# A change to a kernel

A Trainium2 kernel in raw Bass. Each change is traced through the code before it is run; then its result is given, and at the end why.

## The inputs

From the reference program:

~~~python
D_MODEL = 1024
BATCH = 1
SEQ = 512
DEPTH = 2
DEC_BATCH = 1
DEC_SEQ = 64
PAST_LEN = 256
CHUNK = 64
WINDOW = 128
WIN_CHUNKS = WINDOW // CHUNK
HEAD_DIM = 64
N_Q_HEADS = 8
N_KV_HEADS = 2
Q_PER_KV = N_Q_HEADS // N_KV_HEADS
ATT_WIDTH = N_Q_HEADS * HEAD_DIM
KV_WIDTH = N_KV_HEADS * HEAD_DIM
ROPE_THETA = 10000.0
GM_GROUPS = 4
GM_CH = 128
GM_WIDTH = GM_GROUPS * GM_CH
GM_CHUNK = 128
D_MIX = ATT_WIDTH + GM_WIDTH
D_IN = ATT_WIDTH + 2 * KV_WIDTH + 2 * GM_WIDTH
N_EXPERTS = 16
N_EXPERT_GROUPS = 4
EXPERTS_PER_GROUP = N_EXPERTS // N_EXPERT_GROUPS
TOP_K = 2
D_EXPERT = 512
ALPHA = (2 * DEPTH) ** 0.25
BETA = (8 * DEPTH) ** -0.25
LN_EPS = 1e-5
NEG_INF = -1e30
kernel_name = "hymba_swa_sink_gmlp_grouped_moe_stream_step"
_drawn_inputs = setup_inputs
def setup_inputs(seed: int = 0) -> dict:
    key = jax.random.key(seed)
    ks = jax.random.split(key, 24)
    f32 = jnp.float32
    n = lambda k, s: jax.random.normal(k, s, f32)
    cache_len = min(WINDOW, PAST_LEN)
    col_scale = jnp.concatenate([
        jnp.ones((ATT_WIDTH + KV_WIDTH,), f32), jnp.full((KV_WIDTH,), BETA, f32),
        jnp.full((GM_WIDTH,), BETA, f32), jnp.ones((GM_WIDTH,), f32)])
    return {
        "x_prompt": n(ks[0], (BATCH, SEQ, D_MODEL)),
        "x_sample": n(ks[1], (DEC_BATCH, DEC_SEQ, D_MODEL)),
        "cache_k": n(ks[2], (DEPTH, DEC_BATCH, cache_len, N_KV_HEADS, HEAD_DIM)),
        "cache_v": n(ks[3], (DEPTH, DEC_BATCH, cache_len, N_KV_HEADS, HEAD_DIM)),
        "w_in": n(ks[4], (DEPTH, D_MODEL, D_IN)) * (D_MODEL ** -0.5) * col_scale,
        "sinks": 0.5 * n(ks[5], (DEPTH, N_Q_HEADS)),
        "gm_ln_g": 1.0 + 0.02 * n(ks[6], (DEPTH, GM_GROUPS, GM_CH)),
        "gm_ln_b": 0.02 * n(ks[7], (DEPTH, GM_GROUPS, GM_CH)),
        "gm_ws": n(ks[8], (DEPTH, GM_GROUPS, GM_CHUNK, GM_CHUNK)) * (0.5 * GM_CHUNK ** -0.5),
        "gm_bs": 1.0 + 0.1 * n(ks[9], (DEPTH, GM_GROUPS, GM_CHUNK)),
        "out_norm_a": 1.0 + 0.02 * n(ks[10], (DEPTH, ATT_WIDTH)),
        "out_norm_b": 1.0 + 0.02 * n(ks[11], (DEPTH, GM_WIDTH)),
        "w_o": n(ks[12], (DEPTH, D_MIX, D_MODEL)) * (D_MIX ** -0.5) * BETA,
        "ln1_g": 1.0 + 0.02 * n(ks[13], (DEPTH, D_MODEL)),
        "ln1_b": 0.02 * n(ks[14], (DEPTH, D_MODEL)),
        "w_router": n(ks[15], (D_MODEL, N_EXPERTS)) * (D_MODEL ** -0.5),
        "router_bias": 0.01 * n(ks[16], (N_EXPERTS,)),
        "w_gate": n(ks[17], (DEPTH, N_EXPERTS, D_MODEL, D_EXPERT)) * (D_MODEL ** -0.5),
        "w_up": n(ks[18], (DEPTH, N_EXPERTS, D_MODEL, D_EXPERT)) * (D_MODEL ** -0.5) * BETA,
        "w_down": n(ks[19], (DEPTH, N_EXPERTS, D_EXPERT, D_MODEL)) * (D_EXPERT ** -0.5) * BETA,
        "ln2_g": 1.0 + 0.02 * n(ks[20], (DEPTH, D_MODEL)),
        "ln2_b": 0.02 * n(ks[21], (DEPTH, D_MODEL)),
    }
def setup_inputs(seed=0):
    import zlib
    import numpy as np
    out = dict(_drawn_inputs(seed))
    spreads = {}
    factors = {'sinks': 8.0, 'gm_ln_g': 7.362, 'gm_ln_b': 7.668, 'out_norm_a': 5.17, 'out_norm_b': 11.878}
    for name, (base, spread) in spreads.items():
        noise = np.random.default_rng([zlib.crc32(name.encode()), seed]).standard_normal(out[name].shape)
        drawn = base * np.exp(spread * noise) if base else spread * noise
        out[name] = __import__('jax').numpy.asarray(drawn.astype(out[name].dtype))
    for name, factor in factors.items():
        out[name] = (out[name] * factor).astype(out[name].dtype)
    return out
~~~

## The kernel

This version passes the check below. Parts that the changes do not touch are left out, as marked.

~~~python
from contextlib import ExitStack
import numpy as np
import concourse.bass as bass
from concourse import mybir
F32 = mybir.dt.float32
F32R = mybir.dt.float32r
I32 = mybir.dt.int32
BF16 = mybir.dt.bfloat16
U32 = mybir.dt.uint32
ALU = mybir.AluOpType
ACT = mybir.ActivationFunctionType
AX = mybir.AxisListType.X
P = 128
D = 1024
KT_N = D // P
SEQ, DEC, PAST = 512, 64, 256
DEPTH = 2
NT = 5
ROWS = NT * P
HALF = 512
NE = 16
NG = 4
# ... lines 23 to 28 left out
BIG = 1e30
SCALE = 64 ** -0.5
OOB = 1 << 20
UNITS_PROJ = 8
UNITS_WO = 4
EXPERT_UNITS = 6
# ... lines 35 to 41 stand in the diff
SO_MOE = UNITS_PROJ + UNITS_WO
SO_BODY = SO_MOE + 4
SO_LAST = SO_BODY + BODIES * BODY_UNITS
OVB = NE * (BLOCKS - 1)
def fill_plan():
    count = dict.fromkeys("ABCDEFGH", 0)
    at = {}
    def fill(name, bank):
        at[name] = (bank, count[bank], 0)
        count[bank] += 1
    for t in range(NT):
        for h in range(2):
            fill(("xt", t, h), "EF"[h])
# ... lines 55 to 61 left out
    for t in range(NT + 3):
# ... lines 63 to 72 left out
        if t == NT + 1:
            fill("sums", "H")
# ... lines 75 to 93 left out
        at[name] = (bank, count[bank], 2)
        count[bank] += NE
    return at, count
def build(nc, x_prompt, x_sample, cache_k, cache_v, w_in, sinks, gm_ln_g, gm_ln_b, gm_ws, gm_bs,
# ... lines 98 to 102 left out
    with ctx:
        def sb(name, shape, dt=F32):
            return ctx.enter_context(nc.sbuf_tensor(name, shape, dt))
        def sem(name):
            return ctx.enter_context(nc.semaphore(name))
        def over(base, name, shape, dt=F32, at=0):
            return nc.alloc_sbuf_tensor_at(name, shape, dt, offset=base + at)
# ... lines 110 to 113 left out
        base_t = nc.sbuf_base
        arena_t = sb("arena_t", [P, 2 * KT_N * ROWS])
        base_m = nc.sbuf_base
        arena_m = sb("arena_m", [P, NT * (3 * HALF + 256)])
        table = sb("table", [P, 4, HALF])
# ... lines 119 to 125 left out
        xt_hi = over(base_t, "xt_hi", [P, KT_N, ROWS], F32R)
        xt_lo = over(base_t, "xt_lo", [P, KT_N, ROWS], F32R, 4 * KT_N * ROWS)
        keys_hi = over(base_t, "keys_hi", [P, 7 * P], F32R)
        keys_lo = over(base_t, "keys_lo", [P, 7 * P], F32R, at=3584)
        q_hi = over(base_t, "q_hi", [P, 4, P], F32R, at=7168)
        q_lo = over(base_t, "q_lo", [P, 4, P], F32R, at=9216)
        probs = over(base_t, "probs", [P, 2, 4, 2, 256], at=11264)
        probs_t = over(base_t, "probs_t", [P, 2, 4, P], at=27648)
        mask = over(base_t, "mask", [P, 3, 256], at=31744)
        ws_t = over(base_t, "ws_t", [P, 4, P], at=34816)
        consts = over(base_t, "consts", [P, 3 * P + 46 + 8 * NT])
        x1_t = over(base_t, "x1_t", [P, KT_N, P], at=36864)
        h_hi = over(base_t, "h_hi", [P, 4, 2 * P], F32R)
        h_lo = over(base_t, "h_lo", [P, 4, 2 * P], F32R, at=4096)
        raw_far = over(base_t, "raw_far", [P, RX - RB, 4, HALF], at=8192)
        xe_hi = over(base_t, "xe_hi", [P, KT_N, 2 * P], F32R, at=24576)
        xe_lo = over(base_t, "xe_lo", [P, KT_N, 2 * P], F32R, at=32768)
        before_b = over(base_t, "before_b", [P, P], BF16, at=3584)
        ones_b = over(base_t, "ones_b", [P, P], BF16, at=3840)
        iota_far = over(base_t, "iota_far", [P, P], at=4096)
        pick = over(base_t, "pick", [P, (NT + 1) * NE], BF16, at=4608)
        QB = 4 * NT * HALF
        q = over(base_m, "q", [P, NT, HALF])
        u = over(base_m, "u", [P, NT, HALF], at=QB)
        gv = over(base_m, "gv", [P, NT, HALF], at=2 * QB)
        kv = over(base_m, "kv", [P, NT, 256], at=3 * QB)
        rope_a = over(base_m, "rope_a", [P, HALF], at=QB + 3 * 4 * HALF)
        rope_b = over(base_m, "rope_b", [P, HALF], at=QB + 4 * 4 * HALF)
        mt_hi = over(base_m, "mt_hi", [P, KT_N, P], F32R, at=2 * QB)
        mt_lo = over(base_m, "mt_lo", [P, KT_N, P], F32R, at=2 * QB + 4 * D)
        squares = over(base_m, "squares", [P, HALF], at=2 * QB + 8 * D)
        ln1_shift = over(base_m, "ln1_shift", [P, 2, NT * HALF])[:, :, 0:HALF]
        rows = over(base_m, "rows", [P, 2, D])
# ... lines 159 to 165 stand in the diff
        desc4, valid, invalid = consts[:, c0 + 32:c0 + 36], consts[:, c0 + 36:c0 + 41], consts[:, c0 + 41:c0 + 46]
        parts_f = consts[:, c0 + 46:c0 + 46 + 8 * NT]
        at = [0]
        def sm(*shape):
            n = int(np.prod(shape))
            at[0] += n
# ... lines 172 to 175 left out
        sink, bs, rbias, eps = sm(8), sm(4), sm(NE), sm(1)
# ... lines 177 to 179 left out
        mv, sd, rs = sm(NT, 2), sm(NT), sm(NT)
        sq, rms, rn = sm(NT, 2), sm(NT, 2), sm(NT, 2)
        w12, warm = sm(NT, 2), sm(6)
# ... lines 183 to 190 left out
        sums, col_sums = spare[:, 256:256 + 2 * NE], spare[:, 288:288 + 2 * NE]
        raw_logits, neg_mean = spare[:, 320:320 + NT * NE], spare[:, 400:400 + NT]
        offset, spread_cols = spare[:, 408:408 + NE], spare[:, 424:424 + 4 * NE]
        def rcols(k, n, name):
            return over(base_m, name, [P, n], at=3 * QB + 320 * k)
        score, sel, in_group, sel2, pick1, pick2, rcol = (
            rcols(k, NT * NE, n) for k, n in enumerate(("score", "sel", "in_group", "sel2", "pick1", "pick2", "rcol")))
        group8, best1, group_left, best8, best2, left16 = (
            over(base_m, f"last_{k}", [P, 16], at=3 * QB + 4224 + 64 * k)[:, 0:n] for k, n in enumerate((8, 8, 8, 8, 8, 16)))
        work = over(base_m, "work_wide", [P, 6 * NT * NG], at=3 * QB + 4608)
        r20 = [over(base_m, f"r20_{k}", [P, NT * NG], at=3 * QB + 2880 + 96 * k) for k in range(4)]
        r5 = [over(base_m, f"r5_{k}", [P, NT], at=3 * QB + 3840 + 32 * k) for k in range(7)]
        local = over(base_m, "local", [P, 2 * NT], at=2 * QB + 8 * D)
        first_idx = over(base_m, "first_idx", [P, ON_CHIP], at=2 * QB + 8 * D + 160)
        ranked = over(base_m, "ranked", [P, NT, ON_CHIP], at=2 * QB + 8 * D + 192)
        in_slot = over(base_m, "in_slot", [P, ON_CHIP, NT, P], BF16, at=QB + 4 * HALF)
# ... lines 207 to 212 left out
        x1_dram = nc.dram_tensor("x1_rows", [ROWS, D], F32, kind="Internal").ap()
        y2_dram = nc.dram_tensor("y2_rows", [2 * ROWS, D], F32, kind="Internal").ap()
        slot_dram = nc.dram_tensor("slot_rows", [NSLOT, 2], I32, kind="Internal").ap()
        bank = {b: ctx.enter_context(nc.psum_tensor("bank" + b, [P, HALF], F32)) for b in "ABCDEFGH"}
        filled = {b: sem("filled" + b) for b in "ABCDEFGH"}
        freed = {b: sem("freed" + b) for b in "ABCDEFGH"}
        raw_in = [sem(f"raw_in{i}") for i in range(RX)]
        hi_done = sem("hi_done")
        lo_done = sem("lo_done")
        half_used = sem("half_used")
        x0_in, x1_in, x_in, boot = sem("x0_in"), sem("x1_in"), sem("x_in"), sem("boot")
        go = sem("go")
        held_pool, held_act, held_dve, held_pe, held_sp = (sem("held_" + n) for n in ("pool", "act", "dve", "pe", "sp"))
        x_ready = sem("x_ready")
        layer_in = sem("layer_in")
        ws_in, mask_in, consts_in = sem("ws_in"), sem("mask_in"), sem("consts_in")
        hi_x, hi_m, hi_e, hi_h = sem("hi_x"), sem("hi_m"), sem("hi_e"), sem("hi_h")
        q_done, k_done = sem("q_done"), sem("k_done")
        vn_done = sem("vn_done")
        hi_k, hi_q, tril_done = sem("hi_k"), sem("hi_q"), sem("tril_done")
        top_done, exp_done = sem("top_done"), sem("exp_done")
        norm_done = sem("norm_done")
        kv_out = sem("kv_out")
# ... lines 236 to 246 stand in the diff
        cur_done = sem("cur_done")
# ... lines 248 to 255 stand in the diff
        block = ctx.enter_context(nc.Block())
        HALVES = UNITS // 2
        def nth(name, l, i=0, c=0):
            b, base, stride = FILL[name]
            return l * NFILL[b] + (i * stride if stride else 0) + (base + c + 1)
        def wait_filled(eng, name, l, i=0, c=0):
            eng.wait_ge(filled[FILL[name][0]], nth(name, l, i, c))
        def wait_free(eng, name, l, i=0, c=0):
            eng.wait_ge(freed[FILL[name][0]], nth(name, l, i, c))
        def wait_read(eng, name, l, i=0, c=0):
            eng.wait_ge(freed[FILL[name][0]], nth(name, l, i, c) + 1)
        def bank_of(name):
            return bank[FILL[name][0]]
        def done(ins, name):
# ... lines 270 to 277 stand in the diff
            return 256 if s in (2, 3) else HALF
        def place(s):
            return s % RB if s < SO_MOE else (s - SO_MOE) % RX
        def raw_unit(s):
            m = place(s)
            return raw[:, m, :, :] if m < RB else raw_far[:, m - RB, :, :]
        def raw_count(l, s, i=0):
            small_units, big_units = SO_MOE // RB, NE * EXPERT_UNITS // RX
            if s < SO_MOE:
                return 16 * (l * (small_units + big_units) + s // RB + 1)
            nth_there = (s - SO_MOE) // RX + 1 + i * (BODY_UNITS // RX)
            if place(s) < RB:
                return 16 * (l * (small_units + big_units) + small_units + nth_there)
            return 16 * (l * big_units + nth_there)
        def wait_place(sp, l, s, i=0):
            back = RB if RB <= s < SO_MOE + RB else RX
            sp.wait_ge(lo_done, unit_no(l, s, i) + 1 + RX - back)
        def wait_half(act, l, s, i=0):
            act.wait_ge(half_used, l * HALVES + i * (BODY_UNITS // 2) + (s // 2 + 1))
        def wait_slot(act, l, s):
            if s < RB:
                return
            old = s - RB
# ... lines 301 to 304 left out
        def split_hi(act, l, s, i=0, after=None, c=0):
            act.wait_ge(raw_in[place(s)], raw_count(l, s, i))
            if after == "half":
                wait_half(act, l, s - RB, i)
            elif after is not None:
# ... lines 310 to 313 left out
            act.activation(w_hi[:, s % RB, :, 0:n], raw_unit(s)[:, :, 0:n], ACT.Copy).then_inc(hi_done, 1)
        def split_lo(dve, l, s, i=0):
            dve.wait_ge(hi_done, unit_no(l, s, i) + 1)
            n = width(s)
            dve.tensor_tensor(w_lo[:, s % RB, :, 0:n], raw_unit(s)[:, :, 0:n],
                              w_hi[:, s % RB, :, 0:n].bitcast(F32), ALU.subtract).then_inc(lo_done, 1)
        def wait_unit(pe, l, s, i=0):
            pe.wait_ge(lo_done, unit_no(l, s, i) + 1 + RX)
        def hi_out(act, name, l, dst, s, i=0, c=0):
            wait_filled(act, name, l, i, c)
            act.activation(dst, bank_of(name)[:, :].rearrange("p (k n) -> p k n", k=4), ACT.Copy).then_inc(s, 1)
        def lo_out(dve, name, l, lo, hi, s, value, i=0):
            dve.wait_ge(s, value)
            read(dve.tensor_tensor(lo, bank_of(name)[:, :].rearrange("p (k n) -> p k n", k=4), hi.bitcast(F32),
                                   ALU.subtract), name)
# ... lines 329 to 339 stand in the diff
                        body(e, b, ran0 + e * (BLOCKS - 1) + b - 1)
# ... lines 341 to 346 stand in the diff
            return past
        @block.sync
        def _(sp):
            def issue(s, dst, src):
                sp.dma_start(dst, src).then_inc(raw_in[place(s)], 16)
            def load(l, s, src, i=0, n=HALF):
# ... lines 353 to 355 left out
                if s == RB:
# ... lines 357 to 362 left out
            def gate_up(l, s, e, i=0):
                for w in (w_gate, w_up):
                    for k in range(2):
                        load_expert(l, s, w[l, e, k * HALF:(k + 1) * HALF, :].rearrange("(t p) n -> p t n", t=4), i)
# ... lines 367 to 372 left out
            past = new_past(sp)
            with sp.Fori(0, DEPTH) as l:
                s = 0
                for c0, n in ((1280, HALF), (HALF, 256), (0, HALF), (768, HALF)):
                    for k in range(2):
                        load(l, s, w_in[l, k * HALF:(k + 1) * HALF, c0:c0 + n], n=n)
# ... lines 379 to 393 left out
                def block_units(e, b, ran):
                    srcs = [w[l, e, k * HALF:(k + 1) * HALF, :] for w in (w_gate, w_up) for k in range(2)]
                    srcs += [w_down[l, e, :, c * HALF:(c + 1) * HALF] for c in range(2)]
                    for n, src in enumerate(srcs):
                        sp.wait_ge(ov_dve, ran * DVE_STEPS + (1, 4, 5, 6, 7, 10)[n])
                        sp.dma_start(raw[:, n % RB, :, :], src.rearrange("(t p) n -> p t n", p=P)).then_inc(ov_unit, 16)
                def units_used(ran):
                    sp.wait_ge(ov_unit, ran * (16 * 6))
                    sp.sem_inc(held_sp, 1)
                    sp.wait_ge(ov_dve, ran * DVE_STEPS)
                    sp.sem_inc(held_sp, 1)
                overflow(sp, l, past, block_units, held_sp, units_used)
            for t in range(NT):
# ... lines 407 to 409 left out
                else:
                    sp.dma_start(y_sample[0], x[0:DEC, 4, :]).then_inc(stores, 16)
            sp.wait_ge(stores, 16 * NT)
        @block.gpsimd
        def _(pool):
            def hold(s, v):
                pool.wait_ge(s, v)
                pool.sem_inc(held_pool, 1)
            pool.memset(eps, EPS).then_inc(go, 1)
            hold(go, 1)
            pool.memset(x[DEC:P, 4, :], 0.0).then_inc(go, 1)
# ... lines 421 to 433 left out
            past = new_past(pool)
            with pool.Fori(0, DEPTH) as l:
# ... lines 436 to 459 left out
                pool.dma_start(gmv_sample[l, 0], gv[0:DEC, 4, :]).then_inc(kv_out, 16)
                pool.dma_start(table[:, 0:2, :], ln1_g[l].rearrange("(a c) -> a c", a=2).partition_broadcast(P)).then_inc(ln1_g_in, 16)
                hold(filled["F"], nth(("mt", 0, 1), l))
                pool.dma_start(ln1_shift, ln1_b[l].rearrange("(a c) -> a c", a=2).partition_broadcast(P)).then_inc(ln1_b_in, 16)
                for t in range(NT):
                    hold(x1_ready, NT * l + t + 1)
                    pool.dma_start(x1_dram[t * P:(t + 1) * P, :], x[:, t, :]).then_inc(x1_out, 16)
                    if t == 0:
# ... lines 468 to 474 left out
                        pool.tensor_scalar(iota_far[:, :], iota, -float(OOB), None, ALU.add).then_inc(tables_done, 1)
                pool.dma_start(table[:, 0:2, :], ln2_g[l].rearrange("(a c) -> a c", a=2).partition_broadcast(P)).then_inc(table2_in, 16)
                pool.dma_start(table[:, 2:4, :], ln2_b[l].rearrange("(a c) -> a c", a=2).partition_broadcast(P)).then_inc(table2_in, 16)
                hold(rows_zero, l + 1)
# ... lines 479 to 483 left out
                def scatter(e):
                    pool.indirect_dma_start(
                        out=y2_dram, out_offset=bass.IndirectOffsetOnAxis(ap=idx[:, e, 0:1].bitcast(U32), axis=0),
                        in_=expert_out[:, e % 2, :], in_offset=None,
                        bounds_check=2 * ROWS - 1, oob_is_err=False).then_inc(out_sent[e % 2], 16)
                hold(x1_out, 16 * NT * (l + 1))
                for e in range(2):
                    hold(cur_done, 3 * l + e + 1)
                    gather(e, cur_src[:, e:e + 1])
                hold(cur_done, 3 * l + 3)
                for e in range(2, ON_CHIP):
                    hold(filled["F"], nth(("xe", 1), l, 0, e - 2))
                    gather(e, cur_src[:, e:e + 1])
                hold(slots_init, 16 * l + 16)
                hold(slot_done, l + 1)
# ... lines 499 to 501 left out
                        in_=ints[:, c, :], in_offset=None, bounds_check=NSLOT - 1, oob_is_err=False) \
                        .then_inc(slots_out, 16)
                hold(slots_out, 16 * 2 * NT * (l + 1))
                pool.dma_start(idx[:, :, :], slot_dram.rearrange("(e s) o -> s e o", e=NE)[0:P, :, :],
                               allow_slow_non_contiguous=True).then_inc(idx_in, 16)
                hold(idx_in, 16 * l + 16)
# ... lines 508 to 521 stand in the diff
                    pool.indirect_dma_start(
                        out=rows[:, 0, :], out_offset=None, in_=x1_dram,
                        in_offset=bass.IndirectOffsetOnAxis(ap=ov_src[:, 0:1].bitcast(U32), axis=0),
                        bounds_check=ROWS - 1, oob_is_err=False).then_inc(ov_rows, 16)
                    hold(ov_act, ran * ACT_STEPS + 11)
                    hold(ov_dve, ran * DVE_STEPS + 12)
                    pool.indirect_dma_start(
                        out=y2_dram, out_offset=bass.IndirectOffsetOnAxis(ap=ov_pair[:, 0:1].bitcast(U32), axis=0),
# ... lines 530 to 536 stand in the diff
            act.wait_ge(go, 1)
            past = new_past(act)
            def rows_hi_x(l, t):
                for h in range(2):
                    hi_out(act, ("xt", t, h), l, t_cols(xt_hi, h, t), hi_x)
            for t in range(NT):
                rows_hi_x(0, t)
                if t == 0:
                    split_hi(act, 0, 0)
                    act.wait_ge(raw_in[1], 16)
                    act.sem_inc(held_act, 1)
                    act.dma_start(x[:, 1, :], x_prompt[0, P:2 * P, :]).then_inc(x1_in, 16)
                    act.dma_start(x[:, 2:4, :], x_prompt[0, 2 * P:SEQ, :].rearrange("(t p) d -> p t d", p=P)).then_inc(x_in, 16)
                    act.dma_start(x[0:DEC, 4, :], x_sample[0]).then_inc(x_in, 16)
# ... lines 551 to 553 left out
            with act.Fori(0, DEPTH) as l:
# ... lines 555 to 563 left out
                act.activation(gm_sd, gm_var[:, :, 1], ACT.Sqrt, bias=eps).then_inc(gm_sd_done, 1)
# ... lines 565 to 571 left out
                act.sem_inc(held_act, 1)
# ... lines 573 to 584 left out
                def exponentials(t):
                    act.wait_ge(top_done, NT * l + t + 1)
                    for h in range(8):
                        act.activation(probs[:, t % 2, h // 2, h % 2, :], probs[:, t % 2, h // 2, h % 2, :], ACT.Exp,
                                       bias=ntop[:, t % 2, h:h + 1], accum_out=den[:, t % 2, h:h + 1]).then_inc(exp_done, 1)
                    act.activation(esink[:, t % 2, :], sink_top[:, t % 2, :], ACT.Exp).then_inc(exp_done, 1)
                def sums_of_squares(t):
                    if t == 0:
                        wait_read(act, ("gm", NT - 1), l)
                        act.sem_inc(held_act, 1)
                        act.wait_ge(kv_out, 80 * l + 80)
                        act.sem_inc(held_act, 1)
                    wait_read(act, ("o", t), l)
                    act.activation(squares[:, :], q[:, t, :], ACT.Square, scale=HALF ** -0.5,
                                   accum_out=sq[:, t, 0:1])
# ... lines 600 to 602 left out
                    act.activation(rms[:, t, :], sq[:, t, :], ACT.Sqrt, bias=eps).then_inc(rms_done, 1)
                def mixed_hi(t):
                    if t:
                        wait_filled(act, ("wo", 1, t - 1), l)
                        act.sem_inc(held_act, 1)
                    for h in range(2):
                        hi_out(act, ("mt", t, h), l, mt_hi[:, 4 * h:4 * h + 4, :], hi_m)
                def root(t):
                    act.wait_ge(var1_done, NT * l + t + 1)
                    act.activation(sd[:, t:t + 1], mv[:, t, 1:2], ACT.Sqrt, bias=eps).then_inc(sd1_done, 1)
# ... lines 613 to 654 left out
                act.sem_inc(held_act, 1)
# ... lines 656 to 665 left out
                act.activation(rows.rearrange("p a (b n) -> p (a b) n", n=P), ident.unsqueeze(1).to_broadcast([P, 2 * KT_N, P]),
                               ACT.Copy, scale=0.0).then_inc(rows_zero, 1)
# ... lines 668 to 678 left out
                def expert_rows_out(i, c):
                    act.wait_ge(out_free[c % 2], l * (NE // 2) + i + (c // 2 + 1))
                    act.sem_inc(held_act, 1)
# ... lines 682 to 713 left out
                act.sem_inc(held_act, 1)
                for t in range(NT):
                    ins = act.activation(x[:, t, :], x[:, t, :], ACT.Copy, scale=ALPHA)
                ins.then_inc(scaled, 1)
                expert_rows_out(0, NE - 1)
                def block_act(e, b, ran):
                    def hi(dst, src, after):
                        act.wait_ge(ov_pe, ran * PE_STEPS + after)
                        act.activation(dst, src, ACT.Copy).then_inc(ov_act, 1)
                    def unit_hi(n):
                        act.wait_ge(ov_unit, 16 * (ran * 6 + n + 1))
                        act.activation(w_hi[:, n % RB, :, :], raw[:, n % RB, :, :], ACT.Copy).then_inc(ov_act, 1)
# ... lines 726 to 729 left out
                    act.wait_ge(ov_pe, ran * PE_STEPS + 3)
# ... lines 731 to 734 left out
                    act.wait_ge(ov_pe, ran * PE_STEPS + 6)
                    act.activation(expert_out[:, 0, 0:HALF], bank["C"][:, :], ACT.Copy).then_inc(ov_act, 1)
                    act.wait_ge(ov_sent, 16 * (ran + 1))
                overflow(act, l, past, block_act, held_act)
                with act.If(l < DEPTH - 1):
                    for s in range(RB):
                        if s % 2:
                            wait_filled(act, "down1", l, 0, NE - 2 + s // 2)
                        else:
                            wait_half(act, l, UNITS - RB + s)
                        split_hi(act, l + 1, s)
                act.activation(warm[:, 0:1], eps, ACT.Sqrt)
                act.wait_ge(out_free[0], (NE // 2) * (l + 1) + 1)
# ... lines 748 to 772 stand in the diff
                    tail(False)
        @block.vector
        def _(dve):
            dve.sem_inc(lo_done, RX)
            past = new_past(dve)
            def heads(ap, n):
                return ap.rearrange("p (h c d) -> p h c d", h=n, c=2)
            def rotate(psum, n, t, dst, name):
# ... lines 781 to 784 left out
                dve.tensor_tensor(a.rearrange("p (h d) -> p h d", h=n), psum.rearrange("p (h d) -> p h d", h=n), cos, ALU.mult)
                src, dst4 = heads(psum, n), heads(b, n)
                dve.tensor_tensor(dst4[:, :, 0, :], src[:, :, 1, :], sin[:, 0, :].unsqueeze(1).to_broadcast([P, n, 32]), ALU.mult)
                last = dve.tensor_tensor(dst4[:, :, 1, :], src[:, :, 0, :], sin[:, 1, :].unsqueeze(1).to_broadcast([P, n, 32]), ALU.mult)
                if name is not None:
# ... lines 790 to 794 left out
                return dve.tensor_tensor(dst, a, b, ALU.add)
            def row_stats(t):
                for h in range(2):
                    dve.bn_stats(stats[:, t % 2, h, :], x[:, t, h * HALF:(h + 1) * HALF])
                dve.drain()
                return dve.bn_aggr(mv[:, t, :], stats[:, t % 2, :, :])
            def rows_lo_x(l, t):
                for h in range(2):
                    lo_out(dve, ("xt", t, h), l, t_cols(xt_lo, h, t), t_cols(xt_hi, h, t), hi_x, 2 * NT * l + (2 * t + h + 1))
# ... lines 804 to 811 left out
            dve.sem_inc(held_dve, 1)
            with dve.Fori(0, DEPTH) as l:
# ... lines 814 to 833 left out
                dve.sem_inc(held_dve, 1)
                for t in range(NT):
# ... lines 836 to 849 left out
                    dve.tensor_tensor(gv[:, t, :], gv[:, t, :], table[:, 1, :], ALU.add).then_inc(vn_done, 1)
# ... lines 851 to 862 left out
                def scores_out(t):
# ... lines 864 to 879 left out
                    dve.tensor_tensor(sink_top[:, t % 2, :], sink, top[:, t % 2, :], ALU.subtract).then_inc(top_done, 1)
# ... lines 881 to 894 left out
                def rms_norm(t):
# ... lines 896 to 898 left out
                    for b, v in enumerate((q, u)):
                        dve.scalar_tensor_tensor(out=v[:, t, :], in0=v[:, t, :], scalar=rn[:, t, b:b + 1],
                                                 in1=table[:, 2 + b, :], op0=ALU.mult, op1=ALU.mult).then_inc(norm_done, 1)
# ... lines 902 to 909 left out
                def centre(t, gain):
                    xt = x[:, t, :].rearrange("p (a c) -> p a c", a=2)
                    dve.scalar_tensor_tensor(out=xt, in0=xt, scalar=mv[:, t, 0:1], in1=gain, op0=ALU.subtract, op1=ALU.mult)
                def spread(t, shift):
                    dve.reciprocal(rs[:, t:t + 1], sd[:, t:t + 1])
                    dve.drain()
                    xt = x[:, t, :].rearrange("p (a c) -> p a c", a=2)
                    return dve.scalar_tensor_tensor(out=xt, in0=xt, scalar=rs[:, t:t + 1], in1=shift, op0=ALU.mult, op1=ALU.add)
                def layer_norm(t):
                    row_stats(t).then_inc(var1_done, 1)
                    dve.drain()
                    if t == 0:
                        dve.wait_ge(ln1_g_in, 16 * l + 16)
                        dve.sem_inc(held_dve, 1)
# ... lines 924 to 928 left out
                    spread(t, ln1_shift).then_inc(x1_ready, 1)
                def gains():
                    wait_filled(dve, "wst", l)
                    dve.sem_inc(held_dve, 1)
# ... lines 933 to 939 left out
                def sums_out():
                    wait_filled(dve, "sums", l)
                    read(dve.tensor_copy(col_sums, bank_of("sums")[:, 0:2 * NE]), "sums")
# ... lines 943 to 959 left out
                dve.sem_inc(held_dve, 1)
# ... lines 961 to 987 left out
                NB = NT - 1
                NC = NB * NE
                def tiles(v, n=NB):
                    return v.rearrange("p (t e) -> p t e", t=n)
                def over_experts(v, n=NB):
                    return v.unsqueeze(2).to_broadcast([P, n, NE])
                def over_tiles(v, n=NB):
                    return v.unsqueeze(1).to_broadcast([P, n, NE])
                row_stats(NB - 1).then_inc(var1_done, 1)
# ... lines 997 to 1000 left out
                spread(NB - 1, ln1_shift).then_inc(x1_ready, 1)
# ... lines 1002 to 1009 left out
                dve.tensor_tensor(logits[:, 0:NC], logits[:, 0:NC], spread_cols, ALU.add).then_inc(logit_done, 1)
                dve.wait_ge(tables_done, l + 1)
                dve.sem_inc(held_dve, 1)
# ... lines 1013 to 1028 left out
                def first_max(dst, src, n, order, tmp, m, nt=NB):
                    s3, d3, t3 = (v.rearrange("p (a b) -> p a b", b=n) for v in (src, dst, tmp))
                    m = m[:, 0:nt]
                    dve.tensor_reduce(m, s3, AX, ALU.max)
                    dve.drain()
                    dve.tensor_tensor(t3, s3, m.unsqueeze(2).to_broadcast([P, nt, n]), ALU.is_equal)
                    dve.drain()
                    dve.tensor_tensor(t3, t3, order.unsqueeze(1).to_broadcast([P, nt, n]), ALU.mult)
                    dve.drain()
                    dve.tensor_reduce(m, t3, AX, ALU.max)
                    dve.drain()
                    dve.tensor_tensor(d3, t3, m.unsqueeze(2).to_broadcast([P, nt, n]), ALU.is_equal)
                    dve.drain()
                ma, s1, s2, ssum, srec, sl1, sl2 = (r[:, :] for r in r5[0:7])
# ... lines 1043 to 1064 left out
                dve.bn_aggr(mv[:, r, :], stats[:, 0, :, :]).then_inc(var1_done, 1)
# ... lines 1066 to 1086 left out
                xt = x[:, r, :].rearrange("p (a c) -> p a c", a=2)
                dve.drain()
                dve.scalar_tensor_tensor(out=xt, in0=xt, scalar=rs[:, r:NT], in1=ln1_shift,
                                         op0=ALU.mult, op1=ALU.add).then_inc(x1_ready, 1)
# ... lines 1091 to 1101 left out
                last_in = in_group[:, r * NE:]
# ... lines 1103 to 1111 left out
                dve.tensor_scalar(pick[:, r * NE:NT * NE], left16, -8 * BIG, valid[:, r:NT], ALU.is_equal, ALU.mult).then_inc(pick_done, 1)
                far = float(OOB)
                wait_filled(dve, "rank", l)
                dve.scalar_tensor_tensor(out=ranked[:, :, :], in0=tiles(pick[:, 0:NT * NE], NT)[:, :, 0:ON_CHIP], scalar=-far,
                                         in1=tiles(bank_of("rank")[:, 0:NT * NE], NT)[:, :, 0:ON_CHIP], op0=ALU.mult, op1=ALU.add)
                dve.drain()
                def slots_of(e):
                    dve.tensor_tensor(in_slot[:, e, :, :], iota_far[:, :].unsqueeze(1).to_broadcast([P, NT, P]),
                                      ranked[:, :, e].unsqueeze(2).to_broadcast([P, NT, P]), ALU.is_equal).then_inc(in_slot_done, 1)
                def sources(e, n):
                    wait_filled(dve, ("index", e), l)
                    read(dve.tensor_reduce(first_idx[:, e:e + n], bank_of(("index", e))[:, 0:4 * n].rearrange("p (e b) -> p e b", e=n),
                                           AX, ALU.add), ("index", e))
                    dve.drain()
                    dve.tensor_scalar(cur_src[:, e:e + n], first_idx[:, e:e + n], far, 0.5, ALU.add, ALU.mult).then_inc(cur_done, 1)
# ... lines 1127 to 1129 left out
                split_lo(dve, l, 12)
# ... lines 1131 to 1134 left out
                def hidden_out(i, c):
                    wait_read(dve, "gate", l, i, c)
                    wait_filled(dve, "up", l, i, c)
                    read(dve.tensor_tensor(hidden[:, c % 2, :], act_gate[:, c % 2, :], bank_of("up")[:, :], ALU.mult), "up")
# ... lines 1139 to 1141 left out
                split_lo(dve, l, 13)
                slots_of(2)
                rows_lo(0, 0)
                slots_of(3)
                split_lo(dve, l, 14)
                split_lo(dve, l, 15)
                sources(2, 2)
# ... lines 1149 to 1158 stand in the diff
                read(dve.tensor_copy(count_max[:, :], ma[:, 0:1]), "rank")
                def picked(dst, src, v):
                    dve.tensor_tensor(work[:, 0:NT * NE], src, v[:, :], ALU.mult)
                    dve.drain()
                    dve.tensor_reduce(dst, work[:, 0:NT * NE].rearrange("p (t e) -> p t e", t=NT), AX, ALU.add)
                    dve.drain()
                picked(sl1, rcol[:, :], pick1)
                picked(sl2, rcol[:, :], pick2)
                for j, sl in enumerate((sl1, sl2)):
                    dve.scalar_tensor_tensor(out=local[:, j::2], in0=invalid, scalar=far, in1=sl, op0=ALU.mult, op1=ALU.add)
# ... lines 1169 to 1171 left out
                split_lo(dve, l, SO_BODY + 2)
                split_lo(dve, l, SO_BODY + 3)
                def round_of(i, c, s):
                    split_lo(dve, l, s + 4, i)
                    split_lo(dve, l, s + 5, i)
                    hidden_lo(i, c - 1)
                    split_lo(dve, l, s + 6, i)
                    hidden_out(i, c)
                    split_lo(dve, l, s + 7, i)
                with dve.Fori(0, BODIES) as i:
                    for c in (1, 2):
# ... lines 1183 to 1185 left out
                        split_lo(dve, l, s + 8, i)
                        split_lo(dve, l, s + 9, i)
                round_of(0, NE - 1, SO_LAST)
                hidden_lo(0, NE - 1)
                picked(s1, score[:, :], pick1)
                picked(s2, score[:, :], pick2)
                dve.tensor_tensor(ssum, s1, s2, ALU.add)
                dve.drain()
                dve.tensor_tensor(ssum, ssum, padding, ALU.add)
                dve.drain()
# ... lines 1196 to 1202 stand in the diff
                        dve.tensor_tensor(dst, src, hi.bitcast(F32), ALU.subtract).then_inc(ov_dve, 1)
                    def unit_lo(n, after):
                        lo(w_lo[:, n % RB, :, :], raw[:, n % RB, :, :], w_hi[:, n % RB, :, :], after)
                    dve.wait_ge(ov_idx, 16 * (ran + 1))
                    dve.tensor_copy(ov_src[:, :], ov_pair[:, 1:2]).then_inc(ov_dve, 1)
                    for h in range(2):
# ... lines 1209 to 1211 left out
                    dve.wait_ge(ov_act, ran * ACT_STEPS + 7)
                    dve.wait_ge(ov_pe, ran * PE_STEPS + 4)
                    dve.tensor_tensor(hidden[:, 0, :], act_gate[:, 0, :], bank["B"][:, :], ALU.mult).then_inc(ov_dve, 1)
                    lo(h_lo[:, :, 0:P], bank["G"][:, :].rearrange("p (k n) -> p k n", k=4), h_hi[:, :, 0:P], 8)
                    for n in (4, 5):
                        unit_lo(n, 5 + n)
# ... lines 1218 to 1254 stand in the diff
                    tail(False)
        @block.tensor
        def _(pe):
            for b in "ABCDEFGH":
                pe.sem_inc(freed[b], 1)
            pe.wait_ge(x0_in, 16 * 2)
# ... lines 1261 to 1266 left out
            def product(name, col, units, n, last=None, a_hi=xt_hi, a_lo=xt_lo, then=None):
                out = bank_of(name)[:, 0:n]
                steps = [(slot, k0 + j, j) for slot, k0 in units for j in range(4)]
                for m, (slot, k, j) in enumerate(steps):
                    for a, w in ((a_hi, w_hi), (a_hi, w_lo), (a_lo, w_hi)):
                        ins = pe.matmul(out, a[:, k, col:col + P], w[:, slot, j, 0:n],
                                        start=(m == 0 and a is a_hi and w is w_hi),
                                        stop=(m == len(steps) - 1 and a is a_lo))
                    if last is not None and m == 3:
                        ins.then_inc(half_used, 1)
                    if then is not None:
# ... lines 1278 to 1292 left out
            def head(l):
                turn_rows(l, 0)
                for t in range(NT):
                    if 2 <= t + 1 < NT:
                        turn_rows(l, t + 1)
                    wait_read(pe, ("xt", t, 1), l)
# ... lines 1299 to 1301 left out
            past = new_past(pe)
# ... lines 1303 to 1305 left out
            with pe.Fori(0, DEPTH) as l:
# ... lines 1307 to 1413 left out
                for t in range(NT + 3):
# ... lines 1415 to 1427 left out
                    if t == NT + 1:
                        wait_free(pe, "sums", l)
# ... lines 1430 to 1445 left out
                pe.wait_ge(tables_done, l + 1)
# ... lines 1447 to 1526 left out
                def block_pe(e, b, ran):
# ... lines 1528 to 1531 left out
                    def three_pass(out, a_hi, a_lo, units, after):
                        pe.wait_ge(ov_dve, ran * DVE_STEPS + after)
# ... lines 1534 to 1539 left out
                    pe.wait_ge(ov_rows, 16 * (ran + 1))
# ... lines 1541 to 1544 left out
                    pe.wait_ge(ov_dve, ran * DVE_STEPS + 8)
# ... lines 1546 to 1610 left out
~~~

## The check

Each version is built for the chip and then run in the instruction-level simulator with its race detector on. The run must end, and the outputs must be finite and agree with the reference within bounds. A version can fail by a data race, a semaphore race, a deadlock, NaN or inf, wrong values, a read of memory that it has not written, or a refusal by the build. The simulator fills memory that was never written with NaN and refuses most reads of bytes that still belong to an earlier tile. The race detector takes semaphore waits and drains, with what follows from them, as order. Queue order serves between TensorE's matmuls and transposes, except in the row-tile case below; on another engine it does not order a compute instruction's write after an earlier compute instruction's read, whatever the distance. It also counts as data races, when nothing orders them, two engines on one PSUM bank and 32-partition quadrant, reads included; two matmuls from different row tiles of one tiling mode into one bank and quadrant; and two Pool instructions in which different Q7 cores both read or both write the same 16 partitions, the cores being counted from each operand's start partition. A wait on an engine's compute instruction covers its earlier compute instructions. Most reads of SBUF or PSUM bytes last written under another tensor's name are refused, padding included.

## Change 1, to the kernel above

~~~diff
--- before.py
+++ after.py
@@ -35,7 +35,6 @@
 BODY_UNITS = 2 * EXPERT_UNITS
 BODIES = (NE - 2) // 2
 UNITS = UNITS_PROJ + UNITS_WO + NE * EXPERT_UNITS
-YB = 4
 ON_CHIP = 4
 RB = 4
 RX = 6
@@ -159,7 +158,9 @@
         expert_out = over(base_m, "expert_out", [P, 2, D], at=QB)
         act_gate = over(base_m, "act_gate", [P, 2, HALF], at=2 * QB)
         hidden = over(base_m, "hidden", [P, 2, HALF], at=2 * QB + 8 * HALF)
-        y_rows = over(base_m, "y_rows", [P, YB, 2, D])
+        y_first = over(base_t, "y_first", [P, NT - 1, D], at=8192)
+        y_first_last = over(base_m, "y_first_last", [P, D])
+        y_second = over(base_m, "y_second", [P, NT, D], at=8 * HALF)
         before, ones, iota = consts[:, 0:P], consts[:, P:2 * P], consts[:, 2 * P:3 * P]
         c0 = 3 * P
         desc16, slot0 = consts[:, c0:c0 + 16], consts[:, c0 + 16:c0 + 32]
@@ -236,11 +237,11 @@
         ln1_g_in, ln1_b_in, table2_in = sem("ln1_g_in"), sem("ln1_b_in"), sem("table2_in")
         gm_var_done, gm_sd_done, rms_done, var1_done, sd1_done = (
             sem(n) for n in ("gm_var_done", "gm_sd_done", "rms_done", "var1_done", "sd1_done"))
-        var2_done, sd2_done = (sem(n) for n in ("var2_done", "sd2_done"))
+        mean_done, square_done, sd2_done = (sem(n) for n in ("mean_done", "square_done", "sd2_done"))
         scaled = sem("scaled")
         x1_ready, x1_out = sem("x1_ready"), sem("x1_out")
         ln1_t_in, gained_done, logit_done = sem("ln1_t_in"), sem("gained_done"), sem("logit_done")
-        tables_done, w12_done = sem("tables_done"), sem("w12_done")
+        tables_done = sem("tables_done")
         score_done, pick_done, slot_done = sem("score_done"), sem("pick_done"), sem("slot_done")
         slots_init, slots_out, idx_in = sem("slots_init"), sem("slots_out"), sem("idx_in")
         in_slot_done, rows_zero = sem("in_slot_done"), sem("rows_zero")
@@ -248,8 +249,8 @@
         rows_in = [sem("rows_in0"), sem("rows_in1")]
         out_sent = [sem("out_sent0"), sem("out_sent1")]
         out_free = [sem("out_free0"), sem("out_free1")]
-        y_in = [sem(f"y_in{i}") for i in range(YB)]
-        y_used = sem("y_used")
+        y_first_in = [sem(f"y_first_in{t}") for t in range(NT)]
+        y_second_in = [sem(f"y_second_in{t}") for t in range(NT)]
         stores = sem("stores")
         ov_pe, ov_act, ov_dve = sem("ov_pe"), sem("ov_act"), sem("ov_dve")
         ov_unit, ov_idx, ov_rows, ov_sent = sem("ov_unit"), sem("ov_idx"), sem("ov_rows"), sem("ov_sent")
@@ -270,8 +271,6 @@
             ins.then_inc(filled[FILL[name][0]], 1)
         def read(ins, name):
             ins.then_inc(freed[FILL[name][0]], 1)
-        def y_count(l, t):
-            return 16 * ((NT + YB - 1 - t % YB) // YB * l + (t // YB + 1))
         def unit_no(l, s, i=0):
             return l * UNITS + s + i * BODY_UNITS
         def width(s):
@@ -329,11 +328,13 @@
         def t_cols(buf, h, c):
             return buf[:, 4 * h:4 * h + 4, c * P:(c + 1) * P]
         PE_STEPS, ACT_STEPS, DVE_STEPS = 7, 11, 12
-        def overflow(eng, l, past, body, apart, close=None):
+        def overflow(eng, l, past, body, apart, close=None, begin=None, otherwise=None):
             eng.wait_ge(slot_done, l + 1)
             eng.sem_inc(apart, 1)
             most = eng.value_load(count_max[0:1, 0:1], min_val=0, max_val=ROWS)
             with eng.If(most > P):
+                if begin is not None:
+                    begin()
                 ran0 = eng.snap(past, min_val=0, max_val=DEPTH * OVB)
                 with eng.Fori(0, NE) as e:
                     with eng.Fori(1, BLOCKS) as b:
@@ -341,6 +342,9 @@
                 if close is not None:
                     close(ran0 + OVB)
                 eng.reg_add(past, past, OVB)
+            if otherwise is not None:
+                with eng.Else():
+                    otherwise()
         def new_past(eng):
             past = eng.alloc_register("past")
             eng.reg_mov(past, 0)
@@ -508,14 +512,28 @@
                 def gather_next(e):
                     hold(filled["F"], nth(("xe", 1), l, 0, e - 2))
                     gather(e, idx[:, e, 1:2])
-                for e in range(NE):
-                    if e + 4 < NE:
-                        gather_next(e + 4)
+                def send(e):
                     for c in range(2):
                         hold(freed["CD"[c]], nth(f"down{c}", l, 0, e) + 1)
                     scatter(e)
                     hold(out_sent[e % 2], 16 * (l * (NE // 2) + e // 2 + 1))
                     pool.sem_inc(out_free[e % 2], 1)
+                for e in range(NE - 1):
+                    if e + 4 < NE:
+                        gather_next(e + 4)
+                    send(e)
+                def first_outputs():
+                    hold(lo_done, RX + UNITS * (l + 1))
+                    for t in range(NT):
+                        n = P if t < 4 else DEC
+                        pool.dma_start(y_first[0:n, t, :] if t < 4 else y_first_last[0:n, :],
+                                       y2_dram[2 * P * t:2 * P * t + 2 * n, :].rearrange("(p j) n -> p j n", j=2)[:, 0, :]) \
+                            .then_inc(y_first_in[t], 16)
+                def outputs_last(ran):
+                    first_outputs()
+                def outputs_early():
+                    first_outputs()
+                    send(NE - 1)
                 def block_rows(e, b, ran):
                     pool.dma_start(ov_pair[:, :], slot_dram[bass.ds(e * CAP + b * P, P), :]).then_inc(ov_idx, 16)
                     hold(ov_dve, ran * DVE_STEPS + 1)
@@ -530,7 +548,7 @@
                         in_=expert_out[:, 0, :], in_offset=None,
                         bounds_check=2 * ROWS - 1, oob_is_err=False).then_inc(ov_sent, 16)
                     hold(ov_sent, 16 * (ran + 1))
-                overflow(pool, l, past, block_rows, held_pool)
+                overflow(pool, l, past, block_rows, held_pool, outputs_last, lambda: send(NE - 1), outputs_early)
             pool.wait_ge(kv_out, 16 * 5 * DEPTH)
         @block.scalar
         def _(act):
@@ -748,25 +766,23 @@
                 act.sem_inc(held_act, 1)
                 act.wait_ge(out_free[1], (NE // 2) * (l + 1) + 1)
                 act.sem_inc(held_act, 1)
-                act.wait_ge(w12_done, l + 1)
-                act.sem_inc(held_act, 1)
-                for t in range(YB):
+                for t in range(NT):
                     n = P if t < 4 else DEC
-                    act.dma_start(y_rows[0:n, t % YB, :, :],
-                                  y2_dram[2 * P * t:2 * P * t + 2 * n, :].rearrange("(p j) n -> p j n", j=2)).then_inc(y_in[t % YB], 16)
+                    act.dma_start(y_second[0:n, t, :], y2_dram[2 * P * t:2 * P * t + 2 * n, :]
+                                  .rearrange("(p j) n -> p j n", j=2)[:, 1, :]).then_inc(y_second_in[t], 16)
                 def tail(more):
                     def spread(t):
-                        act.wait_ge(var2_done, NT * l + t + 1)
-                        act.activation(sd[:, t:t + 1], mv[:, t, 1:2], ACT.Sqrt, bias=eps).then_inc(sd2_done, 1)
+                        act.wait_ge(mean_done, NT * l + t + 1)
+                        act.activation(y_second[:, t, :], x[:, t, :], ACT.Square, bias=mv[:, t, 0:1],
+                                       accum_out=mv[:, t, 1:2]).then_inc(square_done, 1)
+                        act.drain()
+                        act.activation(sd[:, t:t + 1], mv[:, t, 1:2], ACT.Sqrt, scale=1.0 / D, bias=eps).then_inc(sd2_done, 1)
                     spread(0)
-                    act.wait_ge(y_used, NT * l + 1)
-                    act.dma_start(y_rows[0:DEC, 0, :, :],
-                                  y2_dram[8 * P:8 * P + 2 * DEC, :].rearrange("(p j) n -> p j n", j=2)).then_inc(y_in[0], 16)
                     for t in range(NT):
+                        if t + 1 < NT:
+                            spread(t + 1)
                         if more:
                             rows_hi_x(l + 1, t)
-                        if t + 1 < NT:
-                            spread(t + 1)
                 with act.If(l < DEPTH - 1):
                     tail(True)
                 with act.If(l > DEPTH - 2):
@@ -1149,10 +1165,15 @@
                 split_lo(dve, l, SO_BODY)
                 rows_lo(0, 1)
                 split_lo(dve, l, SO_BODY + 1)
-                first_max(pick1[:, r * NE:], last_in, NE, desc16, work[:, 0:NE], ma, 1)
+                dve.tensor_tensor(tiles(work[:, 0:NT * NE], NT), tiles(pick[:, 0:NT * NE], NT), over_tiles(desc16, NT), ALU.mult)
+                dve.drain()
+                dve.tensor_reduce(ma, tiles(work[:, 0:NT * NE], NT), AX, ALU.max)
+                dve.drain()
+                dve.tensor_tensor(tiles(pick1[:, :], NT), tiles(work[:, 0:NT * NE], NT), over_experts(ma, NT), ALU.is_equal)
+                dve.drain()
                 dve.tensor_scalar(pick1[:, r * NE:], pick1[:, r * NE:], valid[:, r:NT], None, ALU.mult)
                 dve.drain()
-                dve.tensor_tensor(pick2[:, r * NE:], pick[:, r * NE:NT * NE], pick1[:, r * NE:], ALU.subtract)
+                dve.tensor_tensor(pick2[:, :], pick[:, 0:NT * NE], pick1[:, :], ALU.subtract)
                 dve.tensor_tensor(tiles(rcol[:, :], NT), tiles(bank_of("rank")[:, 0:NT * NE], NT), over_tiles(slot0, NT), ALU.add)
                 dve.tensor_reduce(ma[:, 0:1], bank_of("rank")[:, NT * NE:(NT + 1) * NE], AX, ALU.max)
                 dve.drain()
@@ -1196,7 +1217,7 @@
                 dve.reciprocal(srec, ssum)
                 dve.drain()
                 dve.tensor_tensor(w12[:, :, 0], s1, srec, ALU.mult)
-                dve.tensor_tensor(w12[:, :, 1], s2, srec, ALU.mult).then_inc(w12_done, 1)
+                dve.tensor_tensor(w12[:, :, 1], s2, srec, ALU.mult)
                 def block_dve(e, b, ran):
                     def lo(dst, src, hi, after):
                         dve.wait_ge(ov_act, ran * ACT_STEPS + after)
@@ -1218,37 +1239,55 @@
                     dve.wait_ge(ov_pe, ran * PE_STEPS + 7)
                     dve.tensor_copy(expert_out[:, 0, HALF:D], bank["D"][:, :]).then_inc(ov_dve, 1)
                 overflow(dve, l, past, block_dve, held_dve)
+                def add_output(t, j, y, **sums):
+                    n = P if t < 4 else DEC
+                    return dve.scalar_tensor_tensor(out=x[0:n, t, :], in0=y[0:n, :], scalar=w12[0:n, t, j:j + 1], in1=x[0:n, t, :],
+                                                    op0=ALU.mult, op1=ALU.add, **sums)
+                def add_first(t):
+                    dve.wait_ge(y_first_in[t], 16 * l + 16)
+                    dve.sem_inc(held_dve, 1)
+                    add_output(t, 0, y_first[:, t, :] if t < 4 else y_first_last[:, :])
                 def add_second(t):
+                    dve.wait_ge(y_second_in[t], 16 * l + 16)
+                    dve.sem_inc(held_dve, 1)
                     n = P if t < 4 else DEC
-                    if t == 0:
-                        dve.wait_ge(scaled, l + 1)
-                        dve.sem_inc(held_dve, 1)
-                    dve.wait_ge(y_in[t % YB], y_count(l, t))
-                    dve.scalar_tensor_tensor(out=x[0:n, t, :], in0=y_rows[0:n, t % YB, 0, :], scalar=w12[0:n, t, 0:1],
-                                             in1=x[0:n, t, :], op0=ALU.mult, op1=ALU.add)
-                    dve.drain()
-                    dve.scalar_tensor_tensor(out=x[0:n, t, :], in0=y_rows[0:n, t % YB, 1, :], scalar=w12[0:n, t, 1:2],
-                                             in1=x[0:n, t, :], op0=ALU.mult, op1=ALU.add).then_inc(y_used, 1)
-                    dve.drain()
-                    row_stats(t).then_inc(var2_done, 1)
+                    add_output(t, 1, y_second[:, t, :], accum_out=mv[0:n, t, 0:1])
+                    dve.drain()
+                    dve.tensor_scalar(mv[:, t, 0:1], mv[:, t, 0:1], -1.0 / D, None, ALU.mult).then_inc(mean_done, 1)
                 def normalise(t):
                     dve.wait_ge(sd2_done, NT * l + t + 1)
                     spread(t, table[:, 2:4, :]).then_inc(x_ready, 1)
                 with dve.If(l < DEPTH - 1):
-                    for s in range(RB):
+                    for s in range(RB - 1):
                         split_lo(dve, l + 1, s)
                 def tail(more):
                     dve.wait_ge(table2_in, 32 * l + 32)
                     dve.sem_inc(held_dve, 1)
+                    dve.wait_ge(scaled, l + 1)
+                    dve.sem_inc(held_dve, 1)
+                    dve.drain()
                     for t in range(NT):
-                        add_second(t)
+                        add_first(t)
+                    dve.memset(mv[DEC:P, NT - 1, 0:1], 0.0)
+                    dve.drain()
+                    def centre_2(t):
+                        dve.drain()
+                        xt = x[:, t, :].rearrange("p (a c) -> p a c", a=2)
+                        dve.scalar_tensor_tensor(out=xt, in0=xt, scalar=mv[:, t, 0:1], in1=table[:, 0:2, :],
+                                                 op0=ALU.add, op1=ALU.mult)
+                    add_second(0)
+                    for t in range(NT):
+                        if t + 1 < NT:
+                            add_second(t + 1)
+                        dve.wait_ge(square_done, NT * l + t + 1)
+                        dve.sem_inc(held_dve, 1)
+                        centre_2(t)
                         if more and t:
                             rows_lo_x(l + 1, t - 1)
-                        dve.drain()
-                        centre(t, table[:, 0:2, :])
                         normalise(t)
                     if more:
                         rows_lo_x(l + 1, NT - 1)
+                        split_lo(dve, l + 1, RB - 1)
                 with dve.If(l < DEPTH - 1):
                     tail(True)
                 with dve.If(l > DEPTH - 2):
~~~

### Trace

1. The hunks in order.
- Constant `YB` removed.
- `y_rows` replaced by `y_first` (arena_t, byte 8192), `y_first_last` (arena_m, byte 0) and `y_second` (arena_m, byte 4096).
- `var2_done` replaced by `mean_done` and `square_done`; `w12_done` removed.
- `y_in`, `y_used` and `y_count` replaced by `y_first_in[t]` and `y_second_in[t]`.
- `overflow` gains `begin` and `otherwise`, the latter under `eng.Else()`.
- Pool: `send(NE - 1)` moves into the branches; `first_outputs` loads the even rows of `y2_dram`.
- Act: the `w12_done` wait goes; five DMAs load the odd rows; `spread` becomes Square with accumulator, drain, Sqrt.
- DVE: `pick1` and `pick2` are recomputed over all tiles.
- DVE tail: `add_first`, `add_second`, a memset, `centre_2`; `split_lo(dve, l + 1, RB - 1)` moves to the end.

2. Space. `y_first` is 4 × 4096 bytes, 8192 to 24576, exactly `raw_far` (RX − RB = 2 units of 8192). `y_second` spans 4096 to 24576 of arena_m's 35840. `y_first_last` spans 0 to 4096, which is `rows[:, 0]`. All are inside their arenas, and two semaphores net plus six more are below the 256 on the core, of which some are reserved.

3. Who writes each row of `y2_dram`? `pick1` becomes the largest `pick * desc16`. With `desc16` descending, that is the lower-numbered expert, and `pick2 = pick - pick1` is the higher. `local[:, j::2]` takes `sl1` for j = 0, so even rows belong to the lower expert, which is never 15. In the Else branch the even rows therefore hold their final data after `send(14)`. `s1` and `s2` use the same `pick1` and `pick2`, so `w12` stays paired. For padding rows of tile 4, `work` is all zero and `is_equal` gives ones; the `valid` multiply clears them.

4. Else branch on Pool, layer 0. `send(e)` ends in `hold(out_sent[e % 2], ...)`, for e = 14 at 16 × 8 = 128, so scatters 0 to 14 have landed. Then `first_outputs()` issues five reads of `y2_dram` and `send(15)` follows. Its scatter names `out=y2_dram` whole, and nothing waits on `y_first_in` before it. Is this a write after an unordered read? The reads touch bytes 0 to 4096 of every 8192; by step 3 the scatter of expert 15 writes only odd rows, and unused slots are dropped by `bounds_check`. The bytes are disjoint. Whether the detector takes the indexed rows or the whole tensor, the Trainium skill does not say. With disjoint bytes, no failure follows from the printed lines.

5. Writes into `y_first` over `raw_far`. `hold(lo_done, RX + UNITS * (l + 1))`: UNITS = 8 + 4 + 96 = 108, so layer 0 waits for 114, the initial 6 plus all 108 `split_lo`. Each `split_lo` waited on `hi_done`, so both readers of `raw_far` are finished. The value needs neither `send(15)` nor anything later. In layer 1 it is 222, and `unit_no` counts the moved split once, so the total holds. Next layer, `xt_hi` covers 0 to 20480 and `xt_lo` starts there. `rows_hi_x(l + 1, t)` waits for PE's fill; PE's wait on `x_ready` is in lines left out, but the turn of tile 0 needs `normalise(0)`, which follows all five `add_first` and a drain. That chain puts the reads first.

6. `y_first_last` over `rows[:, 0]`. Outside the overflow branch, its latest earlier accessors are gather 14 and PE's transposes of it. `send(14)` held on `freed["C"]` and `freed["D"]` for expert 14's down product, which follows those transposes. In the overflow branch `close` runs after every `hold(ov_sent, ...)`. Only rows 0 to 63 are written, and `add_output` reads `y[0:n, :]` with n = 64.

7. `y_second` writes. They cover `rows[:, 1]`, `in_slot`, `expert_out` (10240 to 18432) and `act_gate` (20480 to 24576). Act first waits `out_free[1] >= 8 * (l + 1) + 1`. Pool still increments it once per odd expert, the eighth time in `send(15)` in either branch, after scatter 15 landed. The old `y_rows` spanned 0 to 32768 and so covered `work` only up to 32768; `work` starts at 30720 + 4608 = 35328, and `score` at 30720. That overlap with `score` was the reason for `w12_done`. The new range ends at 24576, so dropping the wait exposes nothing. In overflow, Act's `wait_ge(ov_sent, 16 * (ran + 1))` covers the block scatters.

8. Square in `spread(t)`. It writes `y_second[:, t, :]` after `mean_done`, whose instruction follows `add_second`'s read and a drain. It reads all 128 partitions of `x[:, 4, :]`; rows 64 to 127 were memset, normalised and scaled under the name `x`. The bias `mv[64:128, 4, 0:1]` is memset to 0 and drained. For t < 4 `accum_out` rewrites `mv[:, t, 0:1]` whole. With `mv0 = -sum / D`, Square gives (x − mean)², and Sqrt with scale 1/D plus eps gives the deviation. `centre_2` adds −mean and multiplies by the gain: the same layer norm.

9. Which operation folds `accum_out` on `scalar_tensor_tensor`? `op1` is add and a sum is wanted. No printed line uses this form, and the Trainium skill describes a Vector accumulator output without giving this builder's rules. All operands are fp32 SBUF starting at partition 0; nothing printed makes it illegal.

10. Neighbours on DVE. A drain precedes `add_first`, ordering the `w12` writes; `scaled` orders Act's scaling. The five `add_first` touch different tiles; a drain separates them from `add_second(0)`. `centre_2(t)` overwrites `x` after `square_done >= 5l + t + 1`. `normalise` has a drain inside `spread` between `centre_2` and its read. The memset of `mv` follows old reads in layer norm 1, separated by many drains; Act's `root` read column 1 only, and its rewrite is behind `mean_done`. In routing, the new write of `work` and the full `pick2` write follow drains; `pick2`'s reader in `picked` comes after the drain before `count_max`.

11. Act's `sd` write and `mv[:, t, 1:2]` read are separated by `act.drain()`. DVE's earlier read of `sd` precedes `mean_done`.

12. Cycle test. Act order: spread 0, spread 1, hi 0, spread 2, hi 1, spread 3, hi 2, spread 4, hi 3, hi 4. DVE at trip t: `add_second(t + 1)`, wait square t, centre, `rows_lo_x(t - 1)`, normalise t. Trip 1 needs hi 0, which needs normalise 0 (done) and follows spread 1 (mean 1 sent in trip 0). Trip 2 needs spread 2, after hi 0. Banks E and F for tile t are freed by `rows_lo_x(t - 1)`, before normalise t. Trip 4 needs spread 4 after hi 2, freed in trip 2 and turned after it. No cycle there.

13. The moved `split_lo(l + 1, 3)`. Units 0 to 3 are (1280, two halves) and (512, two halves). PE's `head` waits for units in lines left out; the printed part needs only `rows_lo_x`. If `head` needed unit 3 before turning tile 2, DVE would stall, but its loop over t serves the first product, units 0 and 1. The order 0, 1, 2, 3 of `lo_done` increments is unchanged.

14. Weighing. Values, counts and overlays close. The riskiest new access is the read of even `y2_dram` rows beside scatter 15, closed only by the `pick1`/`desc16` lines that send expert 15 to odd rows; a data race is the first failure if that is judged coarsely. The builder forms of `Else` and `accum_out` come second. The forecast is a pass.

Verdict before the run: it passes the check (chance of passing: 62 in 100).

### Result

The version passed the check. It also gave the right result on a Trainium2 chip.

## Why change 1 passed

A near version read memory that it had not written, or went out of bounds:

~~~text
RuntimeError: Attempt to read data for sbuf tensor y_first_last_85 (id: 56) accessed memory that's potentially conflicting with
  - rows_80 (line 108, 
~~~

From that version to this one:

~~~diff
--- before.py
+++ after.py
@@ -1241,5 +1241,6 @@
                 overflow(dve, l, past, block_dve, held_dve)
                 def add_output(t, j, y, **sums):
-                    return dve.scalar_tensor_tensor(out=x[:, t, :], in0=y, scalar=w12[:, t, j:j + 1], in1=x[:, t, :],
+                    n = P if t < 4 else DEC
+                    return dve.scalar_tensor_tensor(out=x[0:n, t, :], in0=y[0:n, :], scalar=w12[0:n, t, j:j + 1], in1=x[0:n, t, :],
                                                     op0=ALU.mult, op1=ALU.add, **sums)
                 def add_first(t):
@@ -1250,5 +1251,6 @@
                     dve.wait_ge(y_second_in[t], 16 * l + 16)
                     dve.sem_inc(held_dve, 1)
-                    add_output(t, 1, y_second[:, t, :], accum_out=mv[:, t, 0:1])
+                    n = P if t < 4 else DEC
+                    add_output(t, 1, y_second[:, t, :], accum_out=mv[0:n, t, 0:1])
                     dve.drain()
                     dve.tensor_scalar(mv[:, t, 0:1], mv[:, t, 0:1], -1.0 / D, None, ALU.mult).then_inc(mean_done, 1)
@@ -1267,4 +1269,5 @@
                     for t in range(NT):
                         add_first(t)
+                    dve.memset(mv[DEC:P, NT - 1, 0:1], 0.0)
                     dve.drain()
                     def centre_2(t):
~~~

The change could most easily have broken at tile 4, which has only `DEC` = 64 real rows. `first_outputs` loads `y_first_last[0:n, :]` with n = 64, and `y_first_last` lies on bytes 0 to 4096 of arena_m, which is `rows[:, 0]`. Partitions 64 to 127 of those bytes were last written under the name `rows`.

The deciding rule comes from the check and the message: most reads of SBUF or PSUM bytes last written under another tensor's name are refused. The near version passed `in0=y` whole, so `add_first(4)` read all 128 partitions, and the message names that pair, `y_first_last_85` and `rows_80`. The line that keeps it right is `in0=y[0:n, :]` with `n = P if t < 4 else DEC`. It also protects `y_second[:, 4, :]`, loaded for 64 partitions only; a refusal there is not run.

The narrowing leaves `accum_out=mv[0:n, t, 0:1]` writing 64 partitions while the scaling and the Square bias read 128. `dve.memset(mv[DEC:P, NT - 1, 0:1], 0.0)` sets the rest to 0.

On a chip the wide read would likely feed only padding rows, since `y_sample` stores `x[0:DEC, 4, :]`; not run.

The trace in hindsight. Step 6 closed the risk the near version hit, quoting `y[0:n, :]` with n = 64; step 8 covered the memset.

Step 2 is false: "two semaphores net plus six more". The net gain is five: +1 (`mean_done`, `square_done` for `var2_done`), −1 (`w12_done`), +10 − 5 (`y_in` four, `y_used`).

Step 7 says the overlap with `score` "was the reason for `w12_done`"; that is a guess. Its clause that `y_rows` covered `work` is false: by its own numbers `y_rows` ended at 32768 and `work` starts at 35328. Step 11 misnames its pair: one Sqrt both reads `mv[:, t, 1:2]` and writes `sd`, and `act.drain()` separates that read from Square's accumulator write of `mv[:, t, 1:2]`. Steps 5 and 13 rested on PE waits in left-out lines, step 3 on the unprinted values of `desc16`.

The pass bears on the doubts of steps 4, 9 and 14: `Else` and `accum_out` built, the run raised no race and the values were right. Which branch these inputs took is not printed, so whether the even-row reads ran beside scatter 15 is not shown.

To carry over. When a new overlay buffer is loaded for fewer than 128 partitions, check that every reader is sliced to the same partitions. Then check that any statistic narrowed with it is defined on the remaining partitions before a full-height read.
